# A change to a kernel

A Trainium2 kernel in Tile. Each change is traced through the code before it is run; then its result is given, and at the end why.

## The inputs

From the reference program:

~~~python
D_MODEL = 1024
BATCH = 1
SEQ = 256
DEPTH = 2
CHUNK = 64
Q_BLOCK = 128
EPS = 1e-6
MAX_OFFSET = 4096
HG_HEADS = 4
HG_DK = 128
HG_DV = 128
HG_WIDTH = HG_HEADS * HG_DV
MLA_HEADS = 8
MLA_NOPE = 64
MLA_ROPE = 32
MLA_V = 64
MLA_Q_LORA = 384
MLA_KV_LORA = 256
MLA_DQK = MLA_NOPE + MLA_ROPE
MLA_WIDTH = MLA_HEADS * MLA_V
ROPE_BASE = 10000.0
N_EXPERTS = 16
N_GROUPS = 4
EXPERTS_PER_GROUP = N_EXPERTS // N_GROUPS
TOPK_GROUPS = 1
TOP_K = 2
D_EXPERT = 512
IN_SIZES = (HG_HEADS * HG_DK,
            HG_HEADS * HG_DK,
            HG_HEADS * HG_DV,
            HG_WIDTH,
            MLA_Q_LORA,
            MLA_KV_LORA,
            MLA_ROPE,
            2 * D_MODEL)
IN_COLS = int(sum(IN_SIZES))
IN_SPLITS = tuple(int(v) for v in np.cumsum(IN_SIZES)[:-1])
GRID_W = 64
CTX_LEN = 256
N_MIXERS = 4
BLOCK = 128
WINDOW = 128
WIN_HEADS = 16
WIN_KV = 4
WIN_HD = 64
AX_HEADS = 8
AX_KV = 2
AX_HD = 128
ML_HEADS = 4
ML_DK = 128
ML_DV = 256
ML_CHUNK = 128
D_FF = 2816
def setup_inputs(seed=0):
    out = dict(first_inputs(seed))
    for name, value in second_inputs(seed + 1).items():
        if name != "x":
            out[name + "_2"] = value
    return out
def setup_inputs(seed=0):
    import zlib
    import numpy as np
    out = dict(_drawn_inputs(seed))
    spreads = {}
    factors = {'norm1_g': 3.889,
     'hg_lb_logits': 3.277,
     'hg_norm_g': 3.274,
     'q_norm_g': 3.676,
     'kv_norm_g': 5.863,
     'win_q_norm_2': 8.0,
     'win_k_norm_2': 8.0,
     'win_sink_2': 8.0}
    for name, (base, spread) in spreads.items():
        noise = np.random.default_rng([zlib.crc32(name.encode()), seed]).standard_normal(out[name].shape)
        drawn = base * np.exp(spread * noise) if base else spread * noise
        out[name] = jnp.asarray(drawn.astype(out[name].dtype))
    for name, factor in factors.items():
        out[name] = (out[name] * factor).astype(out[name].dtype)
    return out
~~~

## The kernel

This version passes the check below. Parts that the changes do not touch are left out, as marked.

~~~python
from contextlib import ExitStack, contextmanager, nullcontext
import numpy as np
import concourse.bass as bass
import concourse.tile as tile
from concourse import mybir
from concourse._compat import with_exitstack
F32 = mybir.dt.float32
F32R = mybir.dt.float32r
BF = mybir.dt.bfloat16
I32 = mybir.dt.int32
AF = mybir.ActivationFunctionType
OP = mybir.AluOpType
AX = mybir.AxisListType
PSUM = bass.MemoryType.PSUM
D = 1024
T = 256
KD = D // 128
EPS = 1e-6
NE = 16
SL = 64
# ... lines 21 to 29 left out
PLAN.update({"tm1.b": 1, "tm1.f1": 0, "ffn0.n": 2, "ffn0.g0": 2, "ffn0.g1": 2, "ffn0.g2": 2, "sc.n": 2, "ffn1.n": 2})
# ... lines 31 to 35 left out
def _tables(which):
# ... lines 37 to 39 left out
    def put(name, a):
# ... lines 41 to 43 left out
        at = sum(x.shape[1] for x in parts)
        _CONST_PARTS[name] = (at, a.shape[1])
        parts.append(a)
    put("ident", np.eye(128))
# ... lines 48 to 58 left out
        same = p[:, None] // m == p[None, :] // m
# ... lines 60 to 87 left out
def tile_kernel(ctx, tc, A, out, dbg=None, stop=None):
    nc = tc.nc
    uid = [0]
    def nm(p="t"):
        uid[0] += 1
        return f"{p}_{uid[0]}"
    def pool(name, bufs=1, space=None, es=ctx, side=None):
        kw = dict(name=name, bufs=bufs)
# ... lines 96 to 99 left out
        return es.enter_context(tc.tile_pool(reuse_waits="tile", **kw))
# ... lines 101 to 104 left out
    ring = pool("ring", bufs=6)
    def ctile(shape, dt=F32, name=None):
        n = name or nm("c")
        return const.tile(shape, dt, name=n, tag=n)
    V, S, G, PE = nc.vector, nc.scalar, nc.gpsimd, nc.tensor
# ... lines 110 to 121 left out
    def widen(es, n):
        ext = pool(nm("ringx"), n, es=es)
        rings.extend([ext] * n)
        es.callback(lambda: [rings.remove(ext) for _ in range(n)])
    def load_w(src, r0, kc, c0, n, q=None):
        w = wtile(kc, n)
        (q or nc.sync).dma_start(w, src[r0:r0 + kc * 128, c0:c0 + n].rearrange("(k p) n -> p k n", p=128))
        return w
    def load_runs(src, r0, kc):
        n = src.shape[1]
        w = wtile(kc, n)
        nc.sync.dma_start(w.rearrange("p k n -> p (k n)"), src[r0:r0 + kc * 128].rearrange("(p k) n -> p (k n)", k=kc))
        return w
    rings.extend([ring] * 6)
    cst = ctile([128, _TABLES["tables"].shape[1]], name="cst")
# ... lines 137 to 140 left out
    xtok = [wtile(1, D)[:, 0] for _ in range(2)]
# ... lines 142 to 145 left out
    for i, rows in enumerate(_ROWS):
        n = sum(r for _, r in rows)
# ... lines 148 to 151 left out
    def stage_rows(i, st, queue):
        at = 0
        for name, r in _ROWS[i]:
            if ":" in name:
                base, off = name.split(":")
                flat = A[base].rearrange("l k (n p) -> (l k n) p", p=128)
                src = flat[int(off):int(off) + r]
            else:
                a = A[name]
                pat = {1: "(n p) -> n p", 2: "l (n p) -> (l n) p", 3: "l k (n p) -> (l k n) p"}[len(a.shape)]
                src = a.rearrange(pat, p=128)
            queue.dma_start(st[at:at + r], src)
# ... lines 164 to 166 left out
    first = [tp.tile([128, 128], F32, name=f"stage{i}") for i in range(2)]
    for i in range(2):
        stage_rows(i, first[i], nc.scalar)
    posi = tp.tile([128, T], I32, name="posi")
    nc.scalar.dma_start(posi, A["positions"][0:1, :].to_broadcast([128, T]))
# ... lines 172 to 180 left out
    def later_rows():
        nc.sync.dma_start(rbias, A["router_bias"][None, :].to_broadcast([128, NE]))
        nc.sync.dma_start(sink, A["win_sink_2"].to_broadcast([128, 16]))
# ... lines 184 to 187 left out
    ident = C("ident")
# ... lines 189 to 194 left out
    xT = ctile([128, KD, T], name="xT")
# ... lines 196 to 203 left out
    def sigmoid_(dst, x):
        S.activation(dst, x, AF.Exp, scale=-1.0)
        S.activation(dst, dst, AF.Ln, bias=1.0)
        S.activation(dst, dst, AF.Exp, scale=-1.0)
    flip = [0]
    def evac(dst, src):
        flip[0] ^= 1
        if flip[0]:
            V.tensor_copy(dst, src)
        else:
            S.copy(dst, src)
# ... lines 215 to 221 left out
    def put_cols(pp, i, st):
        n, c0 = stage[i]
        ps = pp.tile([128, 512], F32, name=nm("ps"), tag="ps")
        PE.transpose(ps[:, :n], st[:n], ident[:n, :n])
# ... lines 226 to 228 left out
    put_cols(par, 0, first[0])
# ... lines 230 to 233 left out
    for b, at, v in ((0, SLOTS - 1, 0), (1, SLOTS - 1, 1), (1, SLOTS + 15, 2)):
        V.tensor_copy(crep[b][:, :, at], cact[:, 8 * v:8 * v + 8])
    for t in range(2):
        for g in range(2):
            ps = par.tile([128, 512], F32, name=nm("ps"), tag="ps")
            for k in range(4):
                PE.transpose(ps[:, 128 * k:128 * k + 128], xtok[t][:, 512 * g + 128 * k:512 * g + 128 * k + 128], ident)
            evac(xT[:, 4 * g:4 * g + 4, 128 * t:128 * t + 128], ps.rearrange("p (k t) -> p k t", k=4))
    put_cols(par, 1, first[1])
# ... lines 243 to 252 left out
        V.tensor_scalar(n_, n_, 12582912.0, None, op0=OP.add)
        V.tensor_scalar(n_, n_, 12582912.0, None, op0=OP.subtract)
# ... lines 255 to 274 left out
    V.tensor_copy(identb, ident)
# ... lines 276 to 292 left out
    def ada_init(key):
        m = Obj()
        m.t = ctile([128, 2, 48], name=f"mod{key}")
        mods[key] = m
        return m
    def ada_group(key, js, P, sp):
# ... lines 299 to 304 left out
        ps = P.tile([128, 512], F32, name=nm("ps"), tag="ad")
# ... lines 306 to 311 left out
        S.copy(a, ps)
        p2 = P.tile([128, 4, 128], F32, name=nm("ps"), tag="ad")
        for b in range(4):
            PE.transpose(p2[:, b], a[:, 128 * b:128 * b + 128], ident)
# ... lines 316 to 321 left out
        done.update((key, j) for j in js)
    def mod(key, part, k, v=0):
        assert (key, 2 * part + k // 4) in done
        return mods[key].t[:, v, 8 * part + k:8 * part + k + 1]
    def gain(key, part, gname, goff, name, v=0, t=None, half=None):
# ... lines 327 to 330 left out
        ks = slice(4 * hs[0], 4 * hs[-1] + 4)
# ... lines 332 to 334 left out
    def rstd_of(sumps, n, dst):
        S.activation(dst, sumps, AF.Ln, scale=1.0 / n, bias=epsc[:dst.shape[0]])
        S.activation(dst, dst, AF.Exp, scale=-0.5)
# ... lines 338 to 343 left out
    class Stats:
        def __init__(self, pp, sq, at_once=False):
            self.ps = pp.tile([128, 512], F32, name=nm("ps"), tag="ps")
            self.sq, self.n, self.first = sq, 0, 0 if at_once else KD - 3
        def add(self, k):
# ... lines 349 to 351 left out
            after_square(S.activation(sq, xT[:, k], AF.Square))
            if 0 < n <= self.first:
                V.tensor_tensor(rnorm, rnorm, sq, OP.add)
            if n >= self.first:
                PE.matmul(self.ps[:, :T], ones, rnorm if n == self.first else sq, start=(n == self.first), stop=(n == KD - 1))
            if n == KD - 1:
                rstd_of(self.ps[:, :T], D, rnorm)
    def norm_stats(x, pp, sp, also):
        ps = pp.tile([128, 512], F32, name=nm("ps"), tag="ps")
# ... lines 361 to 365 left out
        r = sp.tile([128, T], F32, name=nm("rs"), tag="rs", bufs=1)
        rstd_of(ps[:, :T], D, r)
        return r
    def split_act(hi, lo, src, lo_eng=None):
        S.copy(hi, src)
        (lo_eng or V).tensor_tensor(lo, src, hi.bitcast(F32), OP.subtract)
    def norm_split(x, gn, sh, pp, sp, w, hh=None, hl=None, before=None, late=None, r=None):
# ... lines 373 to 381 left out
        if late is not None:
            r = norm_stats(x, pp, sp, lambda k: None)
# ... lines 384 to 393 left out
        if before is None:
            r = norm_stats(x, pp, sp, lambda k: V.tensor_scalar(w[k], x[:, k], gn[:, k:k + 1], None, op0=OP.mult))
        else:
            ps = pp.tile([128, 2, T], F32, name=nm("ps"), tag="ps")
# ... lines 398 to 404 left out
            r1 = sp.tile([128, T], F32, name=nm("r1"), tag="r1", bufs=1)
            r = sp.tile([128, T], F32, name=nm("rs"), tag="rs", bufs=1)
            rstd_of(ps[:, 0], D, r1)
            V.tensor_tensor(r, r1, r1, OP.mult)
            V.tensor_tensor(r, r, ps[:, 1], OP.mult)
            rstd_of(r, D, r)
# ... lines 411 to 421 left out
    def pair(hlp, shape):
        n = int(np.prod(shape))
        assert n <= 1024
        r = []
        for p in ("hi", "lo"):
            t = hlp.tile([128, 1024], F32R, name=nm(p), tag="hl")[:, :n]
            if len(shape) > 1:
                names = "abcd"[:len(shape)]
                t = t.rearrange("p (%s) -> p %s" % (" ".join(names), " ".join(names)), **dict(zip(names, shape)))
            r.append(t)
        return r
    def split_to(hi, lo, raw, lo_eng=None):
        S.copy(hi, raw)
        (lo_eng or V).tensor_tensor(lo, raw, hi.bitcast(F32), OP.subtract)
    def split_w(raw, hlp, kc, widths=(128, 128)):
        r, at = [], 0
# ... lines 438 to 446 left out
    def mm3(ps, wh, wl, ah, al, start, stop):
        PE.matmul(ps, wh, ah, start=start, stop=False, skip_group_check=True)
        PE.matmul(ps, wh, al, start=False, stop=False, skip_group_check=True)
        latest[0] = PE.matmul(ps, wl, ah, start=False, stop=stop, skip_group_check=True).ins
    def dense2(pp, ws, a, kc, k0=0, tag="mm"):
        ps = pp.tile([128, 2, T], F32, name=nm("mm"), tag=tag)
        for k in range(kc):
            for b, (wh, wl) in enumerate(ws):
                n = wh.shape[2]
                mm3(ps[:n, b], wh[:, k0 + k], wl[:, k0 + k], a[0](k), a[1](k), k == 0 and b == 0, k == kc - 1)
        return ps
    def dense_tok(pp, ws, hh, hl):
        ps = pp.tile([128, 2, 256], F32, name=nm("mm"), tag="mm")
        for k in range(KD):
            wh, wl = ws[k // 4]
            for t in range(2):
                ts = slice(128 * t, 128 * t + 128)
                mm3(ps[:, t], hh[:, k, ts], hl[:, k, ts], wh[:, k % 4], wl[:, k % 4], k == 0 and t == 0, k == KD - 1)
        return ps
    def weave(steps, fillers):
        fillers = list(fillers)
        for _ in steps:
# ... lines 469 to 472 left out
    def token_mix(l):
        key = (0, l)
        with ExitStack() as es:
# ... lines 476 to 482 left out
            bufs = {"t1": 6, "z": 6, "t2": 4, "ad": 1, "mk": 1, "at": 2, "st3": 2, "kpe": 1, "rq": 1, "tb": 1, "sm": 4}
            class SP:
                def tile(self, shape, dt, name=None, tag=None, bufs=None, bufs_=bufs):
                    tag = {"sq": "t1", "rs": "t1", "adas": "ad", "s2": "t2", "p": "t2", "pT": "t2", "adar": "sm"}.get(tag, tag)
                    return (sq_ if tag in mixing else sp_).tile(shape, dt, name=name, tag=tag, bufs=bufs_[tag])
            sp = SP()
            pp = pool("tmp", 1, PSUM, es)
            def H(shape=(128, 2, T), dt=F32):
                return half.tile(list(shape), dt, name=nm("half"), tag="half")
            class PP:
                def tile(self, shape, dt, name=None, tag=None):
                    return pp.tile(shape, dt, name=name, tag=tag, bufs={"ps": 1, "ad": 1, "mm": 3, "lv": 2, "o": 1}[tag])
            P = PP()
            cst1 = sq_.tile([128, _TABLES["tables1"].shape[1]], F32, name="cst1")
# ... lines 497 to 501 left out
            def bc2(x):
                return x[:, None, :].to_broadcast([x.shape[0], 2, T])
# ... lines 504 to 506 left out
            hl = hp.tile([128, KD, T], F32R, name="hl")
# ... lines 508 to 519 left out
            if l == 0:
                late = [H((128, 3, 128)) for _ in range(2)]
# ... lines 522 to 525 left out
            wt = [H() for _ in range(4)]
            norm_split(xT, None if l == 0 else gn1(), lambda k: mod(key, 0, k), P, sp, [wt[k // 2][:, k % 2] for k in range(KD)], hh, hl,
# ... lines 528 to 532 left out
            R = [Obj() for _ in range(2)]
# ... lines 534 to 556 left out
            def query(s):
# ... lines 558 to 570 left out
                V.tensor_tensor(kd.rearrange("p h (c t) -> p (h c) t", t=64), bl,
                                bl[:, :, 63:64].to_broadcast([128, 8, 64]), OP.subtract)
# ... lines 573 to 575 left out
            def value(s):
# ... lines 577 to 584 left out
                S.copy(r.vt, ps)
# ... lines 586 to 596 left out
            def states(s):
                r = R[s]
                ps = P.tile([128, 2, 2, 128], F32, name=nm("ps"), tag="ps")
                for t in range(2):
                    for i in range(2):
                        PE.transpose(ps[:, t, i], r.kd[:, i, 128 * t:128 * t + 128], ident)
# ... lines 603 to 606 left out
                at_ = [P.tile([128, 4, 128], F32, name=nm("lv"), tag="lv") for _ in range(2)]
                for i in range(2):
                    for c in range(3):
                        rw = slice(64 * (c % 2), 64 * (c % 2) + 64)
                        PE.matmul(at_[c % 2][:, 2 * (c // 2) + i], kdt[rw, c // 2, i], r.vt[rw, c // 2, 128 * i:128 * i + 128],
                                  start=(i == 0 and c < 2), stop=(i == 1), skip_group_check=True)
                S.copy(r.st[:, :, 0], at_[0][:, 0:2])
# ... lines 614 to 617 left out
            def decays(s):
                r = R[s]
                r.Z = []
                for m in (2, 4, 8, 16, 32, 64):
# ... lines 622 to 624 left out
                    V.tensor_tensor(zb, bb, bb[:, :, mh - 1:mh].to_broadcast([128, n, m]), OP.subtract)
# ... lines 626 to 631 left out
            def recur(s):
                r = R[s]
                po = P.tile([128, 2, T], F32, name=nm("o"), tag="o")
                for i in range(2):
                    for t in range(2):
                        ts = slice(128 * t, 128 * t + 128)
                        mk = sp.tile([128, 7, 128], F32, name=nm("mk"), tag="mk")
                        for j0, j1 in ((0, 4), (4, 7)):
                            ps = P.tile([128, 4, 128], F32, name=nm("lv"), tag="lv")
                            for j in range(j0, j1):
                                a_, b_ = (r.Z[j][:, i, ts], r.Z[j][:, i, ts]) if j < 6 else (r.kk[:, i, ts], r.q[:, i, ts])
                                PE.matmul(ps[:, j - j0], a_, b_, start=(j == j0), stop=(j == j1 - 1), skip_group_check=True)
                            V.tensor_tensor(mk[:, j0:j1], ps[:, :j1 - j0], lv[:, j0:j1], OP.mult)
                        at = sp.tile([128, 128], F32, name=nm("at"), tag="at")
                        V.tensor_reduce(at, mk.rearrange("p l t -> p t l"), axis=AX.X, op=OP.add)
                        o = po[:, i]
                        PE.matmul(o[:, ts], r.vt[:, t, 128 * i:128 * i + 128], at, start=(t == 0 and i == 0), stop=False, skip_group_check=True)
                        for c in (2 * t, 2 * t + 1):
                            if c:
                                cs = slice(64 * c, 64 * c + 64)
# ... lines 652 to 656 left out
                pn = P.tile([128, 2, T], F32, name=nm("ps"), tag="ps")
# ... lines 658 to 697 left out
                pq = P.tile([128, 2, T], F32, name=nm("ps"), tag="ps")
# ... lines 699 to 721 left out
            def keys_values():
                raw = load_w(A["w_kv_up"][l], 0, 2, 0, 1024)
                rv = raw.rearrange("p k (h d) -> p k h d", h=8)
                for s in range(2):
# ... lines 726 to 731 left out
                    for b in range(2):
                        kx = M.kx[2 * s + b] = H()
                        for r in (64, 96):
                            S.copy(kx[r:r + 32], M.kpe[r:r + 32, None, :].to_broadcast([32, 2, T]))
                        V.tensor_tensor(kx[0:64], ps[64 * b:64 * b + 64], bc2(M.rq[64 * b:64 * b + 64, 1]), OP.mult)
                pr = P.tile([128, 2, 128], F32, name=nm("ps"), tag="ps")
                for t in range(2):
                    PE.transpose(pr[:, t], M.rq[:, 1, 128 * t:128 * t + 128], ident)
# ... lines 740 to 745 left out
                for t in range(2):
                    ts = slice(128 * t, 128 * t + 128)
                    ps = P.tile([128, 512], F32, name=nm("mm"), tag="mm")
                    for k in range(2):
                        mm3(ps, ka[0](k)[:, ts], ka[1](k)[:, ts], hi[:, k], lo[:, k], k == 0, k == 1)
# ... lines 751 to 755 left out
            tiles = ((0, slice(0, 128)), (1, slice(128, 384)))
            def attend():
                for hb in range(4):
# ... lines 759 to 779 left out
                    for e in range(2):
                        hd = 2 * hb + e
                        pt = P.tile([128, 512], F32, name=nm("ps"), tag="ps")
                        for j in range(3):
                            PE.transpose(pt[:, 128 * j:128 * j + 128], pts[e][:, 128 * j:128 * j + 128], ident)
# ... lines 785 to 848 left out
            ssq = P.tile([128, 512], F32, name=nm("ps"), tag="ps")
            def squares(k):
                sq = sp.tile([128, T], F32, name=nm("sq"), tag="sq") if k else rnorm
                after_square(S.activation(sq, xT[:, k], AF.Square))
# ... lines 853 to 858 left out
                if k == KD - 1:
                    rstd_of(ssq[:, 0:2], D, rtok)
# ... lines 861 to 864 left out
            tp1 = P.tile([128, 512], F32, name=nm("ps"), tag="lv")
            PE.transpose(tp1[0:16, 0:128], g16.rearrange("p a b -> p (a b)"), ident)
            g_row = sp.tile([128, 128], F32, name=nm("grow"), tag="t1")
            V.tensor_copy(g_row[0:16], tp1[0:16, 0:128])
            tp2 = P.tile([128, 512], F32, name=nm("ps"), tag="lv")
            for q in range(4):
                PE.transpose(tp2[0:32, 16 * q:16 * q + 16], g_row[0:16].rearrange("r (c q) -> r q c", q=4)[:, q], ident[0:16, 0:16])
# ... lines 872 to 875 left out
            V.tensor_tensor(wrg, wrt, experts.gn[:, :, None].to_broadcast([128, KD, NE]), OP.mult)
            for k in range(KD):
                PE.matmul(lg[:, 64:64 + NE], mod(key, 3, k).to_broadcast([128, 128]), wrt[:, k], start=(k == 0), stop=(k == KD - 1), skip_group_check=True)
            S.copy(logit0, lg[:, 64:64 + NE])
            for n in range(4):
                ps = dense2(P, split_w(load_w(A["w_out"][l], 0, 8, 256 * n, 256), hlp, 8), mga, 8)
                for e in range(2):
                    k = 2 * n + e
                    V.scalar_tensor_tensor(xT[:, k], ps[:, e], mod(key, 2, k), xT[:, k], op0=OP.mult, op1=OP.add)
                    squares(k)
                    for t in range(2):
                        PE.matmul(lg[:, NE * t:NE * t + NE], xT[:, k, 128 * t:128 * t + 128], wrg[:, k], start=False, stop=(k == KD - 1), skip_group_check=True)
                ada(f"o{n}")
            S.copy(lgs, lg[:, 0:2 * NE].rearrange("p (t e) -> p t e", t=2))
        dump(f"x_tm{l}", xT)
        return experts
    class Experts:
# ... lines 893 to 905 left out
        def turns(self, es):
            widen(es, 6)
            rings.extend([self.ext] * 4)
            es.callback(lambda: [rings.remove(self.ext) for _ in range(4)])
        def spare(self):
            n = len(rings)
            for p in range(len(self.order) - 6, len(self.order)):
                if rings[p % n] is ring:
                    last = [x % n for x in range(len(self.order) - 6, len(self.order))]
                    i = next(i for i in range(n) if i not in last and rings[i] is not ring)
# ... lines 916 to 930 left out
    def moe(l, experts):
        key = (0, l)
        with ExitStack() as es:
# ... lines 934 to 938 left out
            pp = pool("moep", 1, PSUM, es)
            def ps_(tag="gu", shape=(128, 512)):
                return pp.tile(list(shape), F32, name=nm("ps"), tag=tag, bufs={"gu": 2, "t": 1, "y": 1, "yT": 1}[tag])
            class PP:
                def tile(self, shape, dt, name=None, tag=None):
                    return ps_("gu")
            P = PP()
            xps = ps_("yT", (128, KD, T)).rearrange("p (t a) b -> p t (a b)", t=2)
            for k in range(KD):
                for t in range(2):
                    PE.transpose(xps[:, t, 128 * k:128 * k + 128], xT[:, k, 128 * t:128 * t + 128], ident)
# ... lines 950 to 955 left out
            V.tensor_tensor(bi, sc_, rbias[:, None, :].to_broadcast([128, 2, NE]), OP.add)
            be = sp.tile([128, 4, SL], F32, name=nm("be"), tag="heo", bufs=1).rearrange("p a b -> p (a b)")[:, 0:128].rearrange("p (n i j) -> p n i j", i=4, j=4)
# ... lines 958 to 963 left out
            def ahead(m, v):
                n = m.shape[1]
                V.tensor_tensor(m, v[:, :, :, None].to_broadcast([128, n, 4, 4]), v[:, :, None, :].to_broadcast([128, n, 4, 4]), OP.is_ge)
            def ahead_low(m, v):
                n = m.shape[1]
                for i in range(1, 4):
                    V.tensor_tensor(m[:, :, i, 0:i], v[:, :, i:i + 1].to_broadcast([128, n, i]), v[:, :, 0:i], OP.is_gt)
# ... lines 971 to 985 left out
            V.tensor_tensor(mkb.rearrange("p t (g e) -> p (t g) e", e=4), wins, ws[:, 5][:, :, None].to_broadcast([128, 8, 4]), OP.mult)
# ... lines 987 to 998 left out
            V.tensor_tensor(cmb, cmb, mx[:, 1][:, :, None].to_broadcast([128, 2, NE]), OP.mult)
            dump(f"cmb{l}", cmb)
            ht = [mp.tile([128, 2, D], F32R, name=f"ht{i}") for i in range(2)]
            slots = C("slots")
            def rows(g):
                for t in range(2):
                    sl = slice(512 * g, 512 * g + 512)
# ... lines 1006 to 1011 left out
            def gained(dst, ps, k0, n):
                for i in range(n):
                    k = k0 + i
                    if k % 2:
                        S.activation(dst[:, k], ps[:, i], AF.Identity, scale=gainp[:, 0, k:k + 1], bias=gainp[:, 1, k:k + 1])
                    else:
                        V.tensor_scalar(dst[:, k], ps[:, i], gainp[:, 0, k:k + 1], gainp[:, 1, k:k + 1], op0=OP.mult, op1=OP.add)
            def gather(dst, cols_, ks):
                for k0 in ks:
# ... lines 1021 to 1026 left out
                    gained(dst, ps.rearrange("p (k n) -> p k n", n=T), k0, 2)
            def scatter_tab(pg, e, pt, w, n=2):
                pw = sp.tile([128, 2, n, 128 // n], F32, name=nm("pw"), tag="pw", bufs=1)
                ps = ps_("t")
                for t in range(2):
                    V.tensor_scalar(pw[:, t], pg(t).bitcast(F32)[:, None, :].to_broadcast([128, n, 128 // n]), cmb[:, t, e:e + 1], None, op0=OP.mult)
                    PE.transpose(ps[:, 128 * t:128 * t + 128], pw[:, t].rearrange("p a b -> p (a b)"), ident)
                j = sp.tile([128, T], BF, name=nm("jk"), tag="jk", bufs=1)
# ... lines 1035 to 1049 left out
            def swiglu(ps, tag):
                n = ps.shape[1]
                x_ = sp.tile([128, 512], F32, name=nm("gx"), tag=tag, bufs=1)[64:128, 0:n]
# ... lines 1053 to 1055 left out
            def turn(x_, he):
                pt = ps_("t")
                for j in range(4):
                    PE.transpose(pt[:, SL * j:SL * j + SL], x_[:, 256 * (j // 2):256 * (j // 2) + 256].rearrange("p (c k) -> p k c", k=2)[:, j % 2],
                                 ident[64:128, 64:128])
                V.tensor_copy(he, pt[:, :4 * SL].rearrange("p (j s) -> p j s", j=4))
            def turn_few(x_, he, pad=False):
# ... lines 1063 to 1065 left out
                for j in range(2):
                    PE.transpose(pt[:, SL * j:SL * j + SL], x_.rearrange("p (c k) -> p k c", k=2)[:, j], ident[64:128, 64:128])
                V.tensor_copy(he[:, :, 0:SL // 2].rearrange("p (c j) s -> p j c s", c=2),
                              pt[:, :2 * SL].rearrange("p (j c s) -> p j c s", j=2, c=2))
            def cut(e, j, h):
                wd = wts[e, 1]
                return wd[h][:, j] if e == NE - 1 else wd[j // 2][:, j % 2, 512 * h:512 * h + 512]
# ... lines 1073 to 1080 left out
            def down(he, e, w, y, tag):
# ... lines 1082 to 1096 left out
            def run(steps):
                for _ in steps:
                    pass
            def scatter(y, pt):
                for i in range(2):
                    for k in range(4):
                        for h in range(2):
                            r = slice(64 * h, 64 * h + 64)
                            PE.matmul(yT[:, 4 * h + k], y[i][r, 128 * k:128 * k + 128], pt[r], start=False, stop=False, skip_group_check=True)
            def scatter_few(y, pt):
                for i in range(2):
                    for k in range(2):
                        for q in range(4):
                            r = slice(32 * q, 32 * q + 32)
                            PE.matmul(yT[:, 2 * q + k], y[i][r, 128 * k:128 * k + 128], pt[r], start=False, stop=False, skip_group_check=True)
            def beyond(e, w, level):
                at = SL if level == 1 else SL * level - SL // 2
                last = at + SL >= T
                if not last:
                    tc.mark_branch_hint_location(f"over{l}_{e}_{level}", "LikelyTaken", [mybir.EngineType.PE])
                po = sp.tile([128, 2], F32, name=nm("po"), tag="po", bufs=1)
                pg = sp.tile([128, 2, 2 * SL], F32R, name=nm("pg"), tag="pgo", bufs=1)
# ... lines 1119 to 1122 left out
                xr = sp.tile([128, 512], F32, name=nm("xr"), tag="gxo", bufs=1)
                for h in range(2):
# ... lines 1125 to 1129 left out
                    (S.copy if h else V.tensor_copy)(xr[64 * h:64 * h + 64], ps[64 * h:64 * h + 64])
                yield
                ps = ps_("t")
                for j in range(4):
                    PE.transpose(ps[:, 128 * j:128 * j + 128], xr[:, 128 * j:128 * j + 128], ident)
                xo = sp.tile([128, KD, SL], F32, name=nm("xo"), tag="xo", bufs=1)
# ... lines 1136 to 1138 left out
                ptl = sp.tile([128, T], F32R, name=nm("pto"), tag="pto", bufs=1)
                wc = sp.tile([128, 2], F32, name=nm("wc"), tag="wc", bufs=1)
# ... lines 1141 to 1147 left out
                he = sp.tile([128, 4, SL], F32, name=nm("heo"), tag="heo", bufs=1)
                (turn_few if level == 1 else turn)(x_, he)
                y = [sp.tile([128, 256], F32R, name=nm("yo"), tag=f"yo{i}", bufs=1) for i in range(2)] if level == 1 else y_
                for m in (down_few if level == 1 else down)(he, e, wc[:, 1:2], y, "gu"):
                    pass
                (scatter_few if level == 1 else scatter)(y, ptl)
                if not last:
                    with tc.If(counts[e % 4] > (at + SL // 2 if level == 1 else at + SL), label=f"over{l}_{e}_{level}"):
# ... lines 1156 to 1164 left out
            def places(g):
                lists[g] = mp.tile([128, 2, 4 * SL], F32R, name=nm("PG"), tag="PG", bufs=1)
                for t in range(2):
                    placed[0] = V.tensor_tensor(lists[g][:, t].rearrange("p (e s) -> p e s", s=SL), slots[:, None, :].to_broadcast([128, 4, SL]),
                                    pos[:, t, 4 * g:4 * g + 4, None].to_broadcast([128, 4, SL]), OP.is_equal).ins
            def features(g, ks):
                if g not in xgs:
                    xgs[g] = mp.tile([128, KD, 4 * SL], F32, name=nm("xg"), tag="b8", bufs=2)
# ... lines 1173 to 1178 left out
            for e in range(NE):
                g, j = divmod(e, 4)
                if j == 0:
                    _, counts = nc.values_load_multi_w_load_instructions(cnt[0:1, e:e + 4], min_val=0, max_val=T)
# ... lines 1183 to 1190 left out
                tc.mark_branch_hint_location(f"over{l}_{e}", "LikelyTaken", [mybir.EngineType.PE])
# ... lines 1192 to 1194 left out
                if e == 0:
                    yT = ps_("yT", (128, KD, T))
                    with tc.issue_after(m.ins):
                        for i in range(4):
                            zero = chunkb[64:128]
                            PE.matmul(yT[:, 2 * i:2 * i + 2].rearrange("p a (b c) -> p (a b) c", c=128), zero, zero[:, None, :].to_broadcast([64, 4, 128]),
                                      start=True, stop=False, skip_group_check=True)
                x_ = swiglu(ps, "gx")
                tabs[e] = (mp.tile([128, T], F32R, name=nm("PT"), tag="PT", bufs=3), sp.tile([128, 1], F32, name=nm("w2"), tag="w2", bufs=3))
                scatter_tab(lambda t: lists[g][:, t, SL * j:SL * j + SL], e, *tabs[e])
                he[e] = mp.tile([128, 4, SL], F32, name=nm("he"), tag="he", bufs=2)
# ... lines 1206 to 1209 left out
                with tc.If(counts[j] > SL, label=f"over{l}_{e}") as longer:
# ... lines 1211 to 1232 left out
            if l == 0:
                nsq = [0]
                def sq():
                    nsq[0] ^= 1
                    return sp.tile([128, 512], F32, name=nm("sq"), tag="gxo" if nsq[0] else "gx", bufs=1)[:, 0:T]
                st = Stats(P, sq, True)
            pt, w = tabs[NE - 1]
            if l:
                mark = sp.tile([128, 1], F32, name=nm("mark"), tag="wp")
                with tc.issue_after(S.copy(mark, he[NE - 1][:, 0, 0:1]).ins):
                    exp_ln_tables()
                for t in range(2):
                    x2 = sp.tile([128, D], BF, name=nm("x2"), tag="gxo" if t else "gx", bufs=1)
                    rs = sp.tile([128, 2], F32, name=nm("rs"), tag="wc" if t else "po", bufs=1)
                    S.activation(x2, win_raw[t], AF.Square, accum_out=rs[:, 0:1])
                    rstd_of(rs[:, 0:1], D, rs[:, 1:2])
                    V.tensor_scalar(win_raw[t], win_raw[t], rs[:, 1:2], None, op0=OP.mult)
            for h in range(2):
                fs = slice(256 * h, 256 * h + 256)
# ... lines 1252 to 1258 left out
                for i in range(2):
                    for k in range(2):
                        for q in range(2):
                            r = slice(64 * q, 64 * q + 64)
                            m = PE.matmul(yT[:, 4 * h + 2 * q + k], y_[i][r, fs][:, 128 * k:128 * k + 128], pt[r], start=False, stop=False,
                                          skip_group_check=True)
                for k in range(4 * h, 4 * h + 4):
                    V.scalar_tensor_tensor(xT[:, k], yT[:, k], mod(key, 5, k), xT[:, k], op0=OP.mult, op1=OP.add)
# ... lines 1267 to 1273 left out
        dump(f"x_moe{l}", xT)
    win_loads = [lambda t=t: load_w(A["ctx_2"][0], 128 * t, 1, 0, D)[:, 0] for t in range(2)]
    win_loads += [lambda c=c: load_w(A["win_w_qkv_2"][0], 0, 8, c, 256) for c in (1024, 1280)]
    win_raw = []
    def win_attention(l, key):
        with ExitStack() as es:
            hlp = hlp2[0]
            wp = pool("wbig", 1, es=es)
            cst2 = wp.tile([128, _TABLES["tables2"].shape[1]], F32, name="cst2")
# ... lines 1283 to 1289 left out
            pp = pool("wps", 1, PSUM, es)
            class PP:
                def tile(self, shape, dt, name=None, tag=None):
                    tag = {"ad": "ps"}.get(tag, tag)
                    return pp.tile(shape, dt, name=name, tag=tag, bufs={"ps": 3, "mm": 4, "o": 1}[tag])
            P = PP()
            hh, hl, ch, cl = (wide(t) for t in ("hh", "hl", "ch", "cl"))
            kh, kl = [wp.tile([128, 4, 2, T], F32R, name=n) for n in ("kh", "kl")]
            class Blocks:
                def __init__(self, tag):
                    self.t = [sp.tile([128, 2, T], F32, name=nm(tag), tag=tag, bufs=4) for _ in range(4)]
# ... lines 1301 to 1306 left out
            for k in range(0, KD, 2):
                ps = P.tile([128, 2, T], F32, name=nm("ps"), tag="ps")
                for i in range(2):
                    for t in range(2):
                        turned = PE.transpose(ps[:, i, 128 * t:128 * t + 128], cx[t][:, 128 * (k + i):128 * (k + i) + 128], ident)
                w_ = sp.tile([128, 2, T], F32, name=nm("cw"), tag="pTw", bufs=4)
                for i in range(2):
                    if k % 4 < CE:
                        V.tensor_scalar(w_[:, i], ps[:, i], gc[:, k + i:k + i + 1], mod(key, 0, k + i, 1), op0=OP.mult, op1=OP.add)
                    else:
                        S.activation(w_[:, i], ps[:, i], AF.Identity, scale=gc[:, k + i:k + i + 1], bias=mod(key, 0, k + i, 1))
                split_act(ch[:, k:k + 2], cl[:, k:k + 2], w_)
            h, hc = act(hh, hl), act(ch, cl)
# ... lines 1320 to 1322 left out
            wv = [pair(hlp, (4, 256)) for _ in range(2)]
# ... lines 1324 to 1327 left out
            p2 = P.tile([128, 2, T], F32, name=nm("ps"), tag="ps")
            for k in range(KD):
                sq = sp.tile([128, 2, T], F32, name=nm("sq"), tag="hs" if k % 2 else "xk")
                S.activation(sq[:, 0], xT[:, k], AF.Square)
                S.activation(sq[:, 1], xT[:, k], AF.Square, scale=fg[:, k:k + 1])
# ... lines 1333 to 1337 left out
                with tc.issue_after(turned.ins):
                    PE.matmul(p2.rearrange("p a b -> p (a b)"), ones, sq.rearrange("p a b -> p (a b)"), start=(k == PAIR), stop=(k == KD - 1))
            r1 = cosp
            rstd_of(p2[:, 0], D, r1)
            V.tensor_tensor(rnorm, r1, r1, OP.mult)
            V.tensor_tensor(rnorm, rnorm, p2[:, 1], OP.mult)
            rstd_of(rnorm, D, rnorm)
# ... lines 1345 to 1348 left out
            norm_split(xT, gn, lambda k: mod(key, 0, k), P, sp, [wx[:, k] for k in range(KD)], hh, hl, r=rnorm)
            for k in range(KD):
                V.scalar_tensor_tensor(xT[:, k], xT[:, k], col("final_g", k), cosp, op0=OP.mult, op1=OP.mult)
            dump("x_first", xT)
            cosw, sinw = C("cosw"), C("sinw")
            def bc2(x):
                return x[:, None, :].to_broadcast([128, 2, T])
# ... lines 1356 to 1365 left out
                    p2 = P.tile([128, 2, T], F32, name=nm("ps"), tag="ps")
                    PE.matmul(flat(p2), C("swap"), flat(x), start=True, stop=True)
                pn = P.tile([128, 2, T], F32, name=nm("ps"), tag="ps")
# ... lines 1369 to 1377 left out
            qs = [x.rearrange("p (a b) t -> p a b t", b=2) for x in (ch, cl)]
            def keys(c, a):
# ... lines 1380 to 1383 left out
                for p in range(2):
                    ph = slice(64 * p, 64 * p + 64)
                    for d in (p, 1 - p):
                        S.copy(kh[64 * d:64 * d + 64, p:4:2, c], x_[ph])
# ... lines 1388 to 1390 left out
            def queries(i, w):
# ... lines 1392 to 1396 left out
                for p in range(2):
                    ph, pl = slice(64 * p, 64 * p + 64), slice(64 - 64 * p, 128 - 64 * p)
                    hi = qs[g][ph, 2 * s:2 * s + 2, p]
                    S.copy(hi, x_[ph])
# ... lines 1401 to 1406 left out
            evac(vt[:, 2:4], dense_tok(P, wv, ch, cl))
# ... lines 1408 to 1419 left out
            def step(u):
# ... lines 1421 to 1423 left out
                ts = slice(128 * t, 128 * t + 128)
                sc = [P.tile([128, 512], F32, name=nm("mm"), tag="mm") for _ in range(2)]
                sm = sp.tile([128, 16], F32, name=nm("smw"), tag="smw", bufs=4)
                for e in range(2):
                    qe = qs[hb // 4][:, hb % 4, e, ts]
# ... lines 1429 to 1434 left out
                p_ = [sp.tile([128, 512], F32, name=nm("pw"), tag="pw", bufs=4) for _ in range(2)]
# ... lines 1436 to 1442 left out
                for e in range(2):
# ... lines 1444 to 1447 left out
                    pt = P.tile([128, 4, 128], F32, name=nm("ps"), tag="ps")
                    for j in range(4):
                        PE.transpose(pt[:, j], p_[e][:, 128 * j:128 * j + 128], ident)
                    pT.append(sp.tile([128, 4, 128], F32, name=nm("pTw"), tag="pTw", bufs=4))
                    if e:
                        S.copy(pT[e], pt)
# ... lines 1454 to 1460 left out
                split_act(out[0](hb)[:, ts], out[1](hb)[:, ts], po[:, 0:128])
# ... lines 1462 to 1472 left out
            next(q[3])
            for u in range(3, 16):
                step(u)
            residual_dense(A["win_w_o_2"][0], out, key, P, hlp, lambda: sp.tile([128, 2, T], F32, name=nm("sq"), tag="sq")[:, 0],
                           lambda: split_first(ffn_first(l)))
        dump(f"x_mix{l}", xT)
    split_ahead = []
    def split_first(raws):
        for raw in raws:
            split_ahead.append(split_w(raw, hlp2[0], 8))
    def wide(tag):
        return wide2[0].tile([128, KD, T], F32R, name=nm(tag), tag=tag)
    wide2, hlp2 = [], []
    def ffn_first(l):
        for j in range(2):
            yield load_w(A["ffn_w_up_2"][l], 0, 8, FF * j, 256)
    def conv_first():
        for j in (1, 2):
            yield load_w(A["sc_w_in_2"][0], 0, 8, 1024 * j, 256)
    def residual_dense(w_src, a, key, P, hlp, sq, then):
        a = a if callable(a[0]) else act(*a)
        st = Stats(P, sq)
        for g in range(2):
            for s in range(2):
                ws = split_w(load_w(w_src, 0, 8, 512 * g + 256 * s, 256), hlp, 8)
                if g and s:
                    then()
                ps = dense2(P, ws, a, 8)
                for e in range(2):
                    n = 4 * g + 2 * s + e
                    V.scalar_tensor_tensor(xT[:, n], ps[:, e], mod(key, 2, n), xT[:, n], op0=OP.mult, op1=OP.add)
                    st.add(n)
    def conv3(dst, y, w):
        S.activation(dst, y, AF.Copy, scale=w(1))
        V.scalar_tensor_tensor(dst[:, 1:T], y[:, 0:T - 1], w(0), dst[:, 1:T], op0=OP.mult, op1=OP.add)
        V.scalar_tensor_tensor(dst[:, 0:T - 1], y[:, 1:T], w(2), dst[:, 0:T - 1], op0=OP.mult, op1=OP.add)
    def short_conv(l, key):
        with ExitStack() as es:
            hlp = hlp2[0]
            sp = pool("ssm", 2, es=es)
            pp = pool("sps", 1, PSUM, es)
            class PP:
                def tile(self, shape, dt, name=None, tag=None):
                    tag = {"ad": "ps"}.get(tag, tag)
                    return pp.tile(shape, dt, name=name, tag=tag, bufs={"ps": 2, "mm": 6}[tag])
            P = PP()
            hh, hl, zh, zl = (wide(t) for t in ("hh", "hl", "ch", "cl"))
            gn = gain(key, 1, "norm_mix_2", 8 * l, f"gm_{l}")
            wt = [sp.tile([128, 2, T], F32, name=nm("wt"), tag=t) for t in ("y", "y", "d", "d")]
            norm_split(xT, gn, lambda k: mod(key, 0, k), P, sp, [wt[k // 2][:, k % 2] for k in range(KD)], hh, hl, r=rnorm)
            ada_fill("sc.n", P, sp)
            w_in = A["sc_w_in_2"][0]
            for g in range(2):
                for s in range(2):
                    n = 4 * g + 2 * s
                    pc, pu, pb = [dense2(P, split_ahead.pop(0) if split_ahead else split_w(load_w(w_in, 0, 8, 1024 * j + 128 * n, 256), hlp, 8),
                                         act(hh, hl), 8) for j in (1, 2, 0)]
                    y = sp.tile([128, 2, T], F32, name=nm("y"), tag="y")
                    S.copy(y, pc)
                    V.tensor_tensor(y, y, pu, OP.mult)
                    d = sp.tile([128, 2, T], F32, name=nm("d"), tag="d")
                    for e in range(2):
                        conv3(d[:, e], y[:, e], lambda tap: col("sc_conv_2", 8 * tap + n + e))
                    V.tensor_tensor(d, d, pb, OP.mult)
                    split_act(zh[:, n:n + 2], zl[:, n:n + 2], d)
            residual_dense(A["sc_w_out_2"][0], (zh, zl), key, P, hlp, lambda: sp.tile([128, 2, T], F32, name=nm("sq"), tag="y")[:, 0],
                           lambda: split_first(ffn_first(l)))
        dump(f"x_mix{l}", xT)
    def conv_ffn(l, key):
        with ExitStack() as es:
            widen(es, 2)
            more = pool("fhl", 3, es=es)
            turns = [hlp2[0]] * 12 + [more] * 3
            class HL:
                def tile(self, *a, **kw):
                    turns.append(turns.pop(0))
                    return turns[-1].tile(*a, **kw)
            hlp = HL()
            sp = pool("fsm", 2, es=es)
            pp = pool("fps", 1, PSUM, es)
# ... lines 1553 to 1577 stand in the diff
                for s in range(n4 // 2):
                    c0 = 128 * g0 + 256 * s
                    rgu = [load_w(w_up, 0, 8, FF * j + c0, 256) for j in range(2)] if c0 else [None] * 2
                    rd = load_w(w_dn, c0, 2, 0, 1024)
                    cv = []
                    for j, r in enumerate(rgu):
                        ps = dense2(P, split_w(r, hlp, 8) if c0 else split_ahead.pop(0), act(hh, hl), 8)
                        y = sp.tile([128, 2, T], F32, name=nm("y"), tag="y")
                        S.copy(y, ps)
                        d = sp.tile([128, 2, T], F32, name=nm("d"), tag=f"d{j}")
                        for e in range(2):
                            conv3(d[:, e], y[:, e], lambda tap: conv_col(l, tap, j * nb + g0 + 2 * s + e))
                        cv.append(d)
                        if j == 0:
                            V.tensor_scalar(d, d, CLAMP, None, op0=OP.max)
                            sg = sp.tile([128, 2, T], F32, name=nm("sg"), tag="sgf")
                            sigmoid_(sg, d)
                            V.tensor_tensor(d, d, sg, OP.mult)
                    V.tensor_tensor(cv[0], cv[0], cv[1], OP.mult)
                    zh = sp.tile([128, 2, T], F32R, name=nm("zh"), tag="zh")
                    zl = sp.tile([128, 2, T], F32R, name=nm("zl"), tag="zl")
                    split_act(zh, zl, cv[0])
                    wd = []
                    for k in range(2):
                        wd.append(pair(hlp, (1024,)))
# ... lines 1603 to 1618 stand in the diff
    def ada_fill(site, P, sp):
        n = PLAN.get(site, 0)
        while n and todo:
            key, j = todo.pop(0)
            m = 1
            while m < min(n, SLOTS) and todo and todo[0][0] == key:
                todo.pop(0)
                m += 1
            ada_group(key, range(j, j + m), P, sp)
            n -= m
    def finish():
        with ExitStack() as es:
            fp = pool("fin", 1, es=es)
            pp = pool("finp", 2, PSUM, es)
            o = fp.tile([128, 2, D], F32, name="o")
            for t in range(2):
                for g in range(2):
                    ps = pp.tile([128, 512], F32, name=nm("ps"), tag="ps")
                    for k in range(4):
                        PE.transpose(ps[:, 128 * k:128 * k + 128], xT[:, 4 * g + k, 128 * t:128 * t + 128], ident)
                    evac(o[:, t, 512 * g:512 * g + 512], ps)
                nc.sync.dma_start(out[0, 128 * t:128 * t + 128], o[:, t])
    for b_ in range(2):
        for l in range(2):
            ada_init((b_, l))
            todo.extend(((b_, l), j) for j in range(12))
    for l in range(2):
        experts = token_mix(l)
        moe(l, experts)
        if stop == f"moe{l}":
            return finish()
    wide2.append(pool("wide", 1))
    hlp2.append(pool("hl2", 12))
    for l in range(2):
        key = (1, l)
        (win_attention if l == 0 else short_conv)(l, key)
        if stop == f"mix{l}":
            return finish()
# ... lines 1657 to 1663 stand in the diff
        "ffn_conv_2", "ffn_w_down_2", "win_w_qkv_2", "win_q_norm_2", "win_k_norm_2", "win_sink_2", "win_w_o_2",
        "sc_w_in_2", "sc_conv_2", "sc_w_out_2"]
def kernel(**inputs):
    import concourse.bacc as _bacc
    from concourse.bass_utils import run_bass_kernel_spmd as _run
    nc = _bacc.Bacc("TRN2", target_bir_lowering=False, num_devices=1)
    arrays, aps = {}, {}
    for name in _INS + list(_TABLES):
        a = _TABLES[name] if name in _TABLES else np.ascontiguousarray(inputs[name])
        arrays[f"in_{name}_dram"] = a
        aps[name] = nc.dram_tensor(f"in_{name}_dram", a.shape, mybir.dt.from_np(a.dtype), kind="ExternalInput").ap()
    o = nc.dram_tensor("out_0_dram", (1, T, D), F32, kind="ExternalOutput").ap()
    with tile.TileContext(nc) as tc:
        tile_kernel(tc, aps, o)
    r = _run(nc, [arrays], core_ids=[0])
    return r.results[0]["out_0_dram"]
~~~

## The check

Each version is built for the chip and then run in the instruction-level simulator with its race detector on. The run must end, and the outputs must be finite and agree with the reference within bounds. A version can fail by a data race, a semaphore race, a deadlock, NaN or inf, wrong values, a read of memory that it has not written, or a refusal by the build. The simulator fills memory that was never written with NaN and refuses most reads of bytes that still belong to an earlier tile. Tile gives a tile its slot at its first write; tiles of one tag take their slots in the order in which the code first writes them, while other ready work may be reordered; a deadlock over slots is found when the kernel is built.

## Change 1, to the kernel above

~~~diff
--- before.py
+++ after.py
@@ -1553,25 +1553,44 @@
             class PP:
                 def tile(self, shape, dt, name=None, tag=None):
                     tag = {"ad": "ps"}.get(tag, tag)
-                    return pp.tile(shape, dt, name=name, tag=tag, bufs={"ps": 1, "mm": 3, "yT": 1}[tag])
+                    return pp.tile(shape, dt, name=name, tag=tag, bufs={"ps": 1, "mm": 3, "yT": 4}[tag])
             P = PP()
             hh, hl = wide("hh"), wide("hl")
+            if l:
+                xt = wide("ch").bitcast(F32).rearrange("p k t -> p (k t)").rearrange("p (t d) -> p t d", t=2)
+                row = wide("cl").bitcast(F32).rearrange("p k t -> p (k t)")[:, 0:D]
             gn = gain(key, 4, "norm_ffn_2", 8 * l, f"gf_{l}")
             wt = [sp.tile([128, 2, T], F32, name=nm("wt"), tag=t) for t in ("d0", "d0", "d1", "d1")]
             norm_split(xT, gn, lambda k: mod(key, 3, k), P, sp, [wt[k // 2][:, k % 2] for k in range(KD)], hh, hl, r=rnorm)
             ada_fill(f"ffn{l}.n", P, sp)
             w_up, w_dn = A["ffn_w_up_2"][l], A["ffn_w_down_2"][l]
-            yT = pp.tile([128, KD, T], F32, name=nm("yT"), tag="yT")
+            yq = [pp.tile([128, 512], F32, name=nm("yT"), tag="yT") for _ in range(4)]
+            yT = [yq[n // 2][:, T * (n % 2):T * (n % 2) + T] for n in range(KD)]
             first = [True] * 4
             nb = FF // 128
             def down(g, zh, zl, wd):
                 for k in range(2):
                     wdh, wdl = wd[k]
                     last = g + k == nb - 1
-                    for n in range(KD):
+                    for n in range(0 if l else KD):
                         ns = slice(128 * n, 128 * n + 128)
-                        mm3(yT[:, n], wdh[:, ns], wdl[:, ns], zh[:, k], zl[:, k], first[n // 2], last)
+                        mm3(yT[n], wdh[:, ns], wdl[:, ns], zh[:, k], zl[:, k], first[n // 2], last)
                         first[n // 2] = False
+            def down_tok(g, zh, zl, wd):
+                for t in range(2):
+                    ts = slice(128 * t, 128 * t + 128)
+                    for n in range(2):
+                        ns = slice(512 * n, 512 * n + 512)
+                        for k in range(2):
+                            wdh, wdl = wd[k]
+                            mm3(yq[2 * t + n], zh[:, k, ts], zl[:, k, ts], wdh[:, ns], wdl[:, ns], g + k == 0, g + k == nb - 1)
+            def turned(src, dst):
+                ps = P.tile([128, 512], F32, name=nm("ps"), tag="ps")
+                for k in range(4):
+                    PE.transpose(ps[:, 128 * k:128 * k + 128], src(k), ident)
+                S.copy(dst, ps)
+            if l:
+                down = down_tok
             pend = None
             for g0 in range(0, nb, 4):
                 n4 = min(4, nb - g0)
@@ -1603,16 +1622,29 @@
                         split_to(*wd[-1], rd[:, k])
                     if pend:
                         down(*pend)
+                    if l and 8 <= g0 + 2 * s < 12:
+                        t = (g0 + 2 * s - 8) // 2
+                        for g in range(2):
+                            turned(lambda k: xT[:, 4 * g + k, 128 * t:128 * t + 128], xt[:, t, 512 * g:512 * g + 512])
+                        turned(lambda k: mod(key, 5, 4 * t + k).to_broadcast([128, 128]), row[:, 512 * t:512 * t + 512])
                     pend = (g0 + 2 * s, zh, zl, wd)
                 ada_fill(f"ffn{l}.g{g0 // 4}", P, sp)
             if l == 0:
                 split_first(conv_first())
                 st = Stats(P, lambda: sp.tile([128, 2, T], F32, name=nm("sq"), tag="sgf")[:, 0], True)
             down(*pend)
-            for n in range(KD):
-                V.scalar_tensor_tensor(xT[:, n], yT[:, n], mod(key, 5, n), xT[:, n], op0=OP.mult, op1=OP.add)
+            for n in range(0 if l else KD):
+                V.scalar_tensor_tensor(xT[:, n], yT[n], mod(key, 5, n), xT[:, n], op0=OP.mult, op1=OP.add)
                 if l == 0:
                     st.add(n)
+            if l:
+                for t in range(2):
+                    for n in range(2):
+                        ns = slice(512 * n, 512 * n + 512)
+                        o = sp.tile([128, 512], F32, name=nm("o"), tag="sgf")
+                        V.tensor_tensor(o, yq[2 * t + n], row[:, ns], OP.mult)
+                        V.tensor_tensor(o, o, xt[:, t, ns], OP.add)
+                        nc.sync.dma_start(out[0, 128 * t:128 * t + 128, ns], o)
         dump(f"x_ffn{l}", xT)
     todo = []
     done = set()
@@ -1657,7 +1689,6 @@
         conv_ffn(l, key)
         if stop == f"ffn{l}":
             return finish()
-    finish()
 _INS = ["x", "c", "positions", "ada_w", "ada_b", "norm1_g", "w_in", "hg_lb_logits", "hg_norm_g", "q_norm_g", "w_q_up",
         "kv_norm_g", "w_kv_up", "w_br_a", "w_br_b", "w_out", "norm2_g", "w_router", "router_bias", "w_gate", "w_up",
         "w_down", "final_g", "c_2", "ctx_2", "c_ctx_2", "ada_w_2", "ada_b_2", "norm_mix_2", "norm_ffn_2", "ffn_w_up_2",
~~~

### Trace

1. The diff, hunk by hunk.
- Hunk 1a: PSUM tag "yT" in `PP.tile` goes to 4 bufs. For `l == 1`, `xt` (tag "ch") and `row` (tag "cl") are taken from the wide pool as F32 views of F32R tiles.
- Hunk 1b: `yT`, one [128, 8, 256] tile, becomes four [128, 512] tiles `yq`, allocated by `pp.tile(..., tag="yT")` directly. `down_tok` and `turned` are new, and `down = down_tok` for `l == 1`.
- Hunk 2a: `turned` fills `xt` and `row` at two loop trips.
- Hunk 2b: the residual loop is skipped for `l == 1`. A new tail computes `o` (tag "sgf") and DMAs it to `out`.
- Hunk 3: `finish()` is removed.

2. How many slots does tag "yT" get? The pool is `pp = pool("fps", 1, PSUM, es)`, with a default of one buffer. The dictionary `{"ps": 1, "mm": 3, "yT": 4}` is applied only inside `PP.tile`, that is, for calls through `P`. The new line is `yq = [pp.tile([128, 512], F32, name=nm("yT"), tag="yT") for _ in range(4)]`. It calls `pp`, not `P`, and passes no `bufs`. The printed part of the `pool` helper passes its argument on as `kw = dict(name=name, bufs=bufs)`. Lines 96 to 99 are left out; the signature leaves only `space` and `side` for them to handle. No printed call uses `P.tile(..., tag="yT")`. So the 4 is never read, and the four tiles share one slot, one bank. The old tile also came from `pp` with one buffer, but it was the only tile of its tag and spanned four banks.

3. Lifetimes of the four tiles at `l == 0`, the first call of `conv_ffn`. D_FF is 2816, and `nb = FF // 128` is 22. `g0` runs 0, 4, ..., 20, with `n4` equal to 4 except the last, which is 2. That gives 11 pairs with g = 0, 2, ..., 20.
- Trip g0=0, s=0: `pend` is None, so there is no `down`.
- Trip g0=0, s=1: `down(0, ...)` runs. With k=0, n=0 writes `yq[0][:, 0:256]` with start True, and `yq[0]` takes the single slot. n=1 writes `yq[0][:, 256:512]` with start False. n=2 is the first write of `yq[1]`, which needs a slot.
- The slot frees only once all accessors of `yq[0]` finish. These include k=1 of the same call, every later `down` up to `down(20, ...)`, and the final reads `V.scalar_tensor_tensor(xT[:, n], yT[n], ...)` for n = 0, 1.

4. Can the scheduler reorder its way out by finishing all of `yq[0]` before `yq[1]` starts? The order of first writes yq0, yq1, yq2, yq3 would allow that, so the question turns on the other slots.
- The writes of `yq[1]` in `down(0)` read `zh`, `zl` and `wd` of pair 0. These tiles stay live until `yq[1]`, `yq[2]` and `yq[3]` have consumed them.
- `sp = pool("fsm", 2, es=es)` gives tags "zh" and "zl" two slots each. Pair 0 holds slot A and pair 2 holds slot B. Pair 4 needs slot A at `split_act(zh, zl, cv[0])`.
- Slot A is released only after the matmuls into `yq[1..3]` of `down(0)`. Those wait for the "yT" slot, held by `yq[0]`.
- `yq[0]` is released only after `down(4)` writes into it, and that needs `zh` of pair 4.

The cycle is: `yq[1]` first write, then release of `yq[0]`, then `down(4)`, then `zh` of pair 4, then release of `zh` of pair 0, then `yq[1]` first write. No ordering breaks it. The `wd` tiles, from 12 + 3 "hl" slots against 44 down-weight tiles, close a second cycle of the same kind.

5. The same question at `l == 1`. `down_tok(0)` writes `yq[0]`, `yq[1]`, `yq[2]` and `yq[3]` in turn, all from `zh` of pair 0. `yq[0]` is last read in the tail by `V.tensor_tensor(o, yq[2 * t + n], ...)`. The cycle is the same.

6. PSUM space. As written the pool takes 1 + 3 + 1 = 5 banks. With four slots it would take 1 + 3 + 4 = 8, equal to the old total and to the 8 banks per partition. Space causes no refusal.

7. Accumulation flags, supposing four banks.
- `l == 0`: `first[n // 2]` starts each bank once. The odd n finds its bits cleared and overwrites. The Trainium skill, PSUM — Partial Sum Buffer, states this idiom holds for groups on disjoint columns, and columns 0:256 and 256:512 are disjoint.
- `down_tok`: start comes at g + k == 0 and stop at 20 + 1 = 21 = nb − 1. There is one group per bank, 512 columns wide.
- `mm3(ps, zh, zl, wdh, wdl)` adds zh·wdh, zh·wdl and zl·wdh. The stationary operand is [128, 128] and the moving one is [128, 512], which gives tokens by features. These terms are right.

8. The `turned` trips. The condition `8 <= g0 + 2 * s < 12` holds at g0=8, s=0 (t=0) and at g0=8, s=1 (t=1).
- `xt[:, t, 512g:512g+512]` is covered for both t and both g.
- `row[:, 0:512]` takes chunks 0 to 3 and `row[:, 512:1024]` takes chunks 4 to 7. Transposing a column broadcast along the free axis puts the 128 gate values in every partition, matching `ns` in the tail.
- `xT` is not written at `l == 1` after `short_conv`, so `xt` is the correct residual.
- The lambdas are called inside `turned`, while `g` and `t` are current.
- `mod` asserts that (key, 10) is done at t=0 and (key, 11) at t=1. PLAN's earlier entries are left out, so whether those asserts hold at that point is not shown.
- `S.copy` writes F32 through a bitcast view into SBUF from PSUM, which ScalarE can read. Tags "ch" and "cl" were last used by `zh` and `zl` of `short_conv`, whose readers in `residual_dense` end before this layer.

9. The tail. Each `V.tensor_tensor` has at most one PSUM input, and both SBUF inputs start at partition 0. `o` is 2 KiB per partition, the size of the other "sgf" tiles, and has two slots. Four DMAs cover tokens 0:256 by features 0:1024 with no overlap, so dropping `finish()` leaves `out` fully written. Its transposes and evacuations had no other consumer.

10. Weighing. The layout, flags and output coverage are consistent with four banks. The allocation line bypasses `PP.tile`, however, so four tiles whose lifetimes must overlap share one slot. With only two "zh" slots the wait forms a cycle on every schedule, first in `conv_ffn` at `l == 0`. The assert in `mod` is a possible earlier refusal, but the printed lines do not show it failing. The forecast is a slot deadlock on tag "yT", found when the kernel is built.

Verdict before the run: it deadlocks (chance of passing: 5 in 100).

### Result

The version deadlocked.

~~~text
DeadlockException: Deadlock detected!
Tile yT_4193_26341 (needed by I-26644, InstMatmult from kernel.py::448) is waiting for a slot of tag 'yT' of pool 'fps' (bufs=1); all of that tag's slots are held by yT_4192_26340.
Tile w_4300_27172 (needed by I-27173, InstDMACopy from kernel.py::128) is waiting for a slot of tag 'w' of pool 'ringx_4176' (bufs=2); all of that tag's slots are held by w_4245_26728, w_4267_26929.
Tile lo_4266_26878 (needed by I-26880, InstTensorTensor from kernel.py::435) is waiting for a slot of tag 'hl' of pool 'fhl' (bufs=3); all of that tag's slots are held by hi_4230_26630, hi_4232_26634, lo_4231_26631.
Tile hi_4280_27011 (needed by I-27013, InstTensorCopy from kernel.py::434) is waiting for a slot of tag 'hl' of pool 'hl2' (bufs=12); all of that tag's slots are held by hi_4206_26473, hi_4208_26477, hi_4263_26873, hi_4265_26877, hi_4272_26939, hi_4278_27007, lo_4207_26474, lo_4209_26478, lo_4233_26635, lo_4264_26874, lo_4273_26940, lo_4279_27008.
Tile zh_4261_26869 (needed by I-26871, InstTensorCopy from kernel.py::370) is waiting for a slot of tag 'zh' of pool 'fsm' (bufs=2); all of that tag's slots are held by zh_4204_26469, zh_4228_26626.
Tile w_4348_27582 (needed by I-27583, InstDMACopy from kernel.py::128) is waiting for a slot of tag 'w' of pool 'ring' (bufs=6); all of that tag's slots are held by w_4268_26931, w_4269_26933, w_4302_27176, w_4324_27377, w_4325_27379, w_4326_27381.
If the tiles on a line above must be live at the same time, raise bufs= for their tag or give some of them another tag.
  line 1707, in kernel: with tile.TileContext(nc) as tc:
~~~

## Trying a fix

Steps 2 to 4 found this fault. The message's first line is the single slot (bufs=1) of tag yT in pool fps, held by yT_4192 while yT_4193 waits; its zh line is step 4's cycle, with two slots held by zh_4204 and zh_4228. The allocation has to get four slots.

~~~diff
--- before.py
+++ after.py
@@ -1565,5 +1565,5 @@
             ada_fill(f"ffn{l}.n", P, sp)
             w_up, w_dn = A["ffn_w_up_2"][l], A["ffn_w_down_2"][l]
-            yq = [pp.tile([128, 512], F32, name=nm("yT"), tag="yT") for _ in range(4)]
+            yq = [P.tile([128, 512], F32, name=nm("yT"), tag="yT") for _ in range(4)]
             yT = [yq[n // 2][:, T * (n % 2):T * (n % 2) + T] for n in range(KD)]
             first = [True] * 4
~~~

Going through P reads the entry of 4, so each of the four tiles owns a bank and every down can write all of them before zh is released. Tags ps, mm and yT then need 1 + 3 + 4 = 8 banks, exactly what PSUM has and what the old tile used. Remaining risks are the mod assert at l == 1, the release of ch and cl, and the SBUF views, none of which the first run reached for certain. Chance of passing: 85 in 100.

The patched version passed the check.

The run confirms that four slots for `yT` remove the deadlock and that the whole version passes; it was not run on a chip. The patch cures the fault for the check, with every part of the change kept and no order added. Two phrases of the forecast are false. "what the old tile used": the old tile took 4 banks, and 8 was the old pool's total. "none of which the first run reached for certain": the first run stopped on leaving the `TileContext`, after the `mod` asserts had held.

## Why change 1 failed

The rule comes from the code and the message: tiles of one tag that must be live together need as many slots of their tag, and the count that holds is the one the allocating call receives, or the pool's if the call passes no `bufs`. The kernel before the change also allocated through `pp`, but as a single [128, KD, T] tile, so one slot sufficed. No schedule exists for the failing version.

On a chip. The build stops while the instructions are being ordered, so no program exists and nothing reaches a chip.

The trace in hindsight. Step 2 decided it, and step 4 closed the cycle; both hold. Recounts hold: nb 22, 11 pairs, 11 × 2 × 2 = 44 down-weight tiles, 12 + 3 "hl" slots as the message shows, 5 and 8 banks. Step 2 rested on left-out lines of `pool`; the reported bufs=1 confirms it. Step 3 took FF as 2816 without a printed definition. The doubt in steps 8 and 10 about the `mod` asserts is settled: the build reached scheduling, so they held. The second cycle of step 4, over the "hl" slots, also went with the patch, and the patched version showed no further fault.

To carry over. When one tile is split into several tiles of one tag that must be live together, check that the allocating call itself receives the larger `bufs`, or, if it passes none, that its pool has it. A count raised in a wrapper's dictionary does nothing for calls made directly on the pool.
